# Expert-weight prefetch in the mixture-of-experts block loop: more staging buffers in a new order, expert placement order, and hand-over of the final expert's weights

A Trainium2 kernel in raw Bass, reviewed for correctness before it was run.

## The reference

~~~python
import math
import jax
import jax.numpy as jnp
from jax import lax
import numpy as np
D_MODEL = 1024
BATCH = 1
SEQ = 128
DEPTH = 1
DEC_BATCH = 1
DEC_SEQ = 512
PAST_LEN = 128
GRID_W = 64
RMS_EPS = 1e-6
S5_WIDTH = D_MODEL // 2
S5_GROUP = 16
S5_GROUPS = S5_WIDTH // S5_GROUP
S5_STATE = 64
HG_HEADS = 4
HG_DK = 128
HG_DV = (D_MODEL // 2) // HG_HEADS
HG_WIDTH = HG_HEADS * HG_DV
HG_KW = HG_HEADS * HG_DK
HG_CHUNK = 64
N_EXPERTS = 16
N_GROUPS = 4
EXPERTS_PER_GROUP = N_EXPERTS // N_GROUPS
TOP_K = 2
D_FF = D_MODEL
MOE_BLOCK = 128
IN_COLS = S5_WIDTH + 3 * HG_KW + 2 * HG_WIDTH + 2 * D_MODEL
IN_SPLITS = (S5_WIDTH, S5_WIDTH + HG_KW, S5_WIDTH + 2 * HG_KW, S5_WIDTH + 3 * HG_KW,
             S5_WIDTH + 3 * HG_KW + HG_WIDTH, S5_WIDTH + 3 * HG_KW + 2 * HG_WIDTH,
             S5_WIDTH + 3 * HG_KW + 2 * HG_WIDTH + D_MODEL)
kernel_name = 'hybrid_s5_hgrn2_moe_diffusion_step'
def rmsnorm(x, w):
    xf = x.astype(jnp.float32)
    y = xf * lax.rsqrt(jnp.mean(xf * xf, axis=-1, keepdims=True) + RMS_EPS)
    return y.astype(x.dtype) * w
def adaln(cvec, w_ada, b_ada):
    m = jax.nn.silu(cvec) @ w_ada + b_ada
    return jnp.split(m[:, None, :], 6, axis=-1)
def grid_pos_embed(rows, dtype):
    f32 = jnp.float32
    r = jnp.repeat(jnp.arange(rows, dtype=f32), GRID_W)
    col = jnp.tile(jnp.arange(GRID_W, dtype=f32), rows)
    quarter = D_MODEL // 4
    omega = 1.0 / (10000.0 ** (jnp.arange(quarter, dtype=f32) / quarter))
    def axis_embed(p):
        ang = p[:, None] * omega[None, :]
        return jnp.concatenate([jnp.sin(ang), jnp.cos(ang)], axis=-1)
    return jnp.concatenate([axis_embed(r), axis_embed(col)], axis=-1).astype(dtype)
def s5_scan(bu, lam_bar):
    a = jnp.broadcast_to(lam_bar, bu.shape)
    def combine(e1, e2):
        a1, b1 = e1
        a2, b2 = e2
        return a1 * a2, a2 * b1 + b2
    return lax.associative_scan(combine, (a, bu), axis=1)[1]
def s5_mixer(u, h0, lam_re, lam_im, log_step, b_re, b_im, c_re, c_im, s5_d, w_glu, b_glu):
    f32 = jnp.float32
    bsz, L, _ = u.shape
    uf = u.astype(f32).reshape(bsz, L, S5_GROUPS, S5_GROUP)
    uc = uf.astype(jnp.complex64)
    b_c = lax.complex(b_re.astype(f32), b_im.astype(f32))
    c_c = lax.complex(c_re.astype(f32), c_im.astype(f32))
    total = None
    finals = []
    for d in range(2):
        lam = lax.complex(jnp.minimum(lam_re[d].astype(f32), -1e-4), lam_im[d].astype(f32))
        step = jnp.exp(log_step[d].astype(f32))[:, None]
        lam_bar = jnp.exp(lam * step)
        b_bar = ((lam_bar - 1.0) / lam)[:, :, None] * b_c
        ud = uc if d == 0 else uc[:, ::-1]
        bu = jnp.einsum('blgc,gpc->blgp', ud, b_bar)
        if h0 is not None:
            bu = bu.at[:, 0].add(lam_bar * h0[:, d])
        st = s5_scan(bu, lam_bar)
        finals.append(st[:, -1])
        st = st if d == 0 else st[:, ::-1]
        total = st if total is None else total + st
    y = jnp.einsum('gcp,blgp->blgc', c_c, total).real + s5_d.astype(f32) * uf
    g = jax.nn.gelu(y.reshape(bsz, L, S5_WIDTH))
    out = g * jax.nn.sigmoid(g @ w_glu.astype(f32) + b_glu.astype(f32))
    return out.astype(u.dtype), jnp.stack(finals, axis=1)
def gla_chunked(q, k, v, logf, h0):
    bsz, L, H, _ = q.shape
    dv = v.shape[-1]
    n = L // HG_CHUNK
    def chunks(t):
        return t.reshape(bsz, n, HG_CHUNK, H, t.shape[-1]).transpose(1, 0, 3, 2, 4)
    tri = jnp.tril(jnp.ones((HG_CHUNK, HG_CHUNK), dtype=bool))[:, :, None]
    def step(S, blk):
        qb, kb, vb, gb = blk
        bcum = jnp.cumsum(gb, axis=2)
        rel = bcum[:, :, :, None, :] - bcum[:, :, None, :, :]
        decay = jnp.exp(jnp.where(tri, rel, -jnp.inf))
        att = jnp.einsum('bhtd,bhsd,bhtsd->bhts', qb, kb, decay)
        o = jnp.einsum('bhts,bhsv->bhtv', att, vb) + jnp.einsum('bhtd,bhdv->bhtv', qb * jnp.exp(bcum), S)
        btot = bcum[:, :, -1:]
        S = S * jnp.exp(btot[:, :, 0])[..., None] + jnp.einsum('bhsd,bhsv->bhdv', kb * jnp.exp(btot - bcum), vb)
        return S, o
    S, o = lax.scan(step, h0, (chunks(q), chunks(k), chunks(v), chunks(logf)))
    return o.transpose(1, 0, 3, 2, 4).reshape(bsz, L, H, dv), S
def hgrn2_mixer(q_in, f_fwd, f_bwd, i_in, g_out, h0, lb, norm_w):
    f32 = jnp.float32
    bsz, L, _ = q_in.shape
    q = jax.nn.silu(q_in.astype(f32).reshape(bsz, L, HG_HEADS, HG_DK)) * (HG_DK ** -0.5)
    v = i_in.astype(f32).reshape(bsz, L, HG_HEADS, HG_DV)
    total = None
    finals = []
    for d, f_raw in enumerate((f_fwd, f_bwd)):
        f = lb[d] + (1.0 - lb[d]) * jax.nn.sigmoid(f_raw.astype(f32))
        f = f.reshape(bsz, L, HG_HEADS, HG_DK)
        k, logf = 1.0 - f, jnp.log(f)
        args = (q, k, v, logf) if d == 0 else (q[:, ::-1], k[:, ::-1], v[:, ::-1], logf[:, ::-1])
        s0 = jnp.zeros((bsz, HG_HEADS, HG_DK, HG_DV), f32) if h0 is None else h0[:, d]
        o, S = gla_chunked(*args, s0)
        finals.append(S)
        o = o if d == 0 else o[:, ::-1]
        total = o if total is None else total + o
    o = total * lax.rsqrt(jnp.mean(total * total, axis=-1, keepdims=True) + RMS_EPS)
    o = o.reshape(bsz, L, HG_WIDTH) * norm_w.astype(f32) * jax.nn.silu(g_out.astype(f32))
    return o.astype(q_in.dtype), jnp.stack(finals, axis=1)
def moe_ffn(x, router_w, router_b, w_gate, w_up, w_down):
    f32 = jnp.float32
    n_tok, dm = x.shape
    scores = jax.nn.sigmoid(x.astype(f32) @ router_w.astype(f32))
    sel = (scores + router_b.astype(f32)).reshape(n_tok, N_GROUPS, EXPERTS_PER_GROUP)
    group_score = lax.top_k(sel, 2)[0].sum(-1)
    best = jnp.argmax(group_score, axis=-1)
    in_group = jnp.take_along_axis(sel, best[:, None, None], axis=1)[:, 0]
    _, local = lax.top_k(in_group, TOP_K)
    expert = best[:, None] * EXPERTS_PER_GROUP + local
    wts = jnp.take_along_axis(scores, expert, axis=1)
    wts = wts / jnp.sum(wts, axis=-1, keepdims=True)
    n_slots = n_tok * TOP_K
    flat_e = expert.reshape(-1)
    order = jnp.argsort(flat_e)
    e_sorted = flat_e[order]
    counts = jnp.zeros((N_EXPERTS,), jnp.int32).at[flat_e].add(1)
    padded = (counts + MOE_BLOCK - 1) // MOE_BLOCK * MOE_BLOCK
    pad_end = jnp.cumsum(padded)
    pad_start = pad_end - padded
    raw_start = jnp.cumsum(counts) - counts
    dest = pad_start[e_sorted] + jnp.arange(n_slots, dtype=jnp.int32) - raw_start[e_sorted]
    n_blocks = -(-n_slots // MOE_BLOCK) + N_EXPERTS
    tok = order // TOP_K
    xb = jnp.zeros((n_blocks * MOE_BLOCK, dm), x.dtype).at[dest].set(x[tok])
    blk_expert = jnp.minimum(
        jnp.searchsorted(pad_end, jnp.arange(n_blocks, dtype=jnp.int32) * MOE_BLOCK, side='right'),
        N_EXPERTS - 1)
    def expert_block(args):
        xe, e = args
        return (jax.nn.silu(xe @ w_gate[e]) * (xe @ w_up[e])) @ w_down[e]
    yb = lax.map(expert_block, (xb.reshape(n_blocks, MOE_BLOCK, dm), blk_expert)).reshape(-1, dm)
    y_slot = yb[dest] * wts.reshape(-1)[order][:, None].astype(x.dtype)
    return jax.ops.segment_sum(y_slot, tok, num_segments=n_tok)
def trunk_layer(x, cvec, s5_h0, hg_h0, lb, w_ada, b_ada, norm1_w, norm2_w, w_in,
                lam_re, lam_im, log_step, b_re, b_im, c_re, c_im, s5_d, w_glu, b_glu,
                hg_norm_w, w_br_s5, w_br_hg, w_out, router_w, router_b, w_gate, w_up, w_down):
    shift1, scale1, gate1, shift2, scale2, gate2 = adaln(cvec, w_ada, b_ada)
    h = rmsnorm(x, norm1_w) * (1.0 + scale1) + shift1
    u, q_in, f_fwd, f_bwd, i_in, g_out, gate_s5, gate_hg = jnp.split(h @ w_in, IN_SPLITS, axis=-1)
    y_s5, s5_fin = s5_mixer(u, s5_h0, lam_re, lam_im, log_step, b_re, b_im, c_re, c_im, s5_d, w_glu, b_glu)
    y_hg, hg_fin = hgrn2_mixer(q_in, f_fwd, f_bwd, i_in, g_out, hg_h0, lb, hg_norm_w)
    merged = jax.nn.sigmoid(gate_s5) * (y_s5 @ w_br_s5) + jax.nn.sigmoid(gate_hg) * (y_hg @ w_br_hg)
    x = x + gate1 * (merged @ w_out)
    h = rmsnorm(x, norm2_w) * (1.0 + scale2) + shift2
    bsz, L, _ = x.shape
    ffn = moe_ffn(h.reshape(bsz * L, D_MODEL), router_w, router_b, w_gate, w_up, w_down)
    x = x + gate2 * ffn.reshape(bsz, L, D_MODEL)
    return x, s5_fin, hg_fin
def setup_inputs(seed: int = 0) -> dict:
    key = jax.random.key(seed)
    ks = iter(jax.random.split(key, 40))
    f32 = jnp.float32
    def nrm(shape, scale):
        return scale * jax.random.normal(next(ks), shape, f32)
    G, P = S5_GROUPS, S5_STATE
    n_idx = jnp.arange(P, dtype=f32)
    return {
        'x_prompt': nrm((BATCH, SEQ, D_MODEL), 1.0),
        'x_sample': nrm((DEC_BATCH, DEC_SEQ, D_MODEL), 1.0),
        'state_s5_re': nrm((DEC_BATCH, DEPTH, 2, G, P), 0.3),
        'state_s5_im': nrm((DEC_BATCH, DEPTH, 2, G, P), 0.3),
        'state_hg': nrm((DEC_BATCH, DEPTH, 2, HG_HEADS, HG_DK, HG_DV), 0.3),
        'c': nrm((DEC_BATCH, D_MODEL), 1.0),
        'c_ctx': nrm((D_MODEL,), 1.0),
        'w_ada': nrm((DEPTH, D_MODEL, 6 * D_MODEL), 0.5 * D_MODEL ** -0.5),
        'b_ada': nrm((DEPTH, 6 * D_MODEL), 0.01),
        'norm1_w': 1.0 + nrm((DEPTH, D_MODEL), 0.01),
        'norm2_w': 1.0 + nrm((DEPTH, D_MODEL), 0.01),
        'w_in': nrm((DEPTH, D_MODEL, IN_COLS), D_MODEL ** -0.5),
        's5_lam_re': -0.5 + nrm((DEPTH, 2, G, P), 0.01),
        's5_lam_im': math.pi * n_idx + nrm((DEPTH, 2, G, P), 0.01),
        's5_log_step': jax.random.uniform(next(ks), (DEPTH, 2, G), f32, math.log(1e-3), math.log(1e-1)),
        's5_b_re': nrm((DEPTH, G, P, S5_GROUP), (2 * S5_GROUP) ** -0.5),
        's5_b_im': nrm((DEPTH, G, P, S5_GROUP), (2 * S5_GROUP) ** -0.5),
        's5_c_re': nrm((DEPTH, G, S5_GROUP, P), (2 * P) ** -0.5),
        's5_c_im': nrm((DEPTH, G, S5_GROUP, P), (2 * P) ** -0.5),
        's5_d': nrm((DEPTH, G, S5_GROUP), 0.5),
        's5_w_glu': nrm((DEPTH, S5_WIDTH, S5_WIDTH), S5_WIDTH ** -0.5),
        's5_b_glu': nrm((DEPTH, S5_WIDTH), 0.01),
        'hg_lb_logits': nrm((DEPTH, 2, HG_KW), 0.1),
        'hg_norm_w': 1.0 + nrm((DEPTH, HG_WIDTH), 0.01),
        'w_br_s5': nrm((DEPTH, S5_WIDTH, D_MODEL), S5_WIDTH ** -0.5),
        'w_br_hg': nrm((DEPTH, HG_WIDTH, D_MODEL), HG_WIDTH ** -0.5),
        'w_out': nrm((DEPTH, D_MODEL, D_MODEL), D_MODEL ** -0.5),
        'router_w': nrm((D_MODEL, N_EXPERTS), D_MODEL ** -0.5),
        'router_b': nrm((N_EXPERTS,), 0.01),
        'moe_w_gate': nrm((DEPTH, N_EXPERTS, D_MODEL, D_FF), D_MODEL ** -0.5),
        'moe_w_up': nrm((DEPTH, N_EXPERTS, D_MODEL, D_FF), D_MODEL ** -0.5),
        'moe_w_down': nrm((DEPTH, N_EXPERTS, D_FF, D_MODEL), D_FF ** -0.5),
        'norm_f_w': 1.0 + nrm((D_MODEL,), 0.01),
    }
def reference(x_prompt, x_sample, state_s5_re, state_s5_im, state_hg, c, c_ctx, w_ada, b_ada,
              norm1_w, norm2_w, w_in, s5_lam_re, s5_lam_im, s5_log_step, s5_b_re, s5_b_im,
              s5_c_re, s5_c_im, s5_d, s5_w_glu, s5_b_glu, hg_lb_logits, hg_norm_w, w_br_s5,
              w_br_hg, w_out, router_w, router_b, moe_w_gate, moe_w_up, moe_w_down, norm_f_w):
    f32 = jnp.float32
    probs = jax.nn.softmax(hg_lb_logits.astype(f32), axis=0)
    lower_bounds = jnp.cumsum(probs, axis=0) - probs[0]
    rows = x_sample.shape[1] // GRID_W
    xs = x_sample + grid_pos_embed(rows, x_sample.dtype)[None]
    xp = x_prompt
    new_s5, new_hg = [], []
    for l in range(DEPTH):
        lw = (lower_bounds[l], w_ada[l], b_ada[l], norm1_w[l], norm2_w[l], w_in[l],
              s5_lam_re[l], s5_lam_im[l], s5_log_step[l], s5_b_re[l], s5_b_im[l], s5_c_re[l], s5_c_im[l],
              s5_d[l], s5_w_glu[l], s5_b_glu[l], hg_norm_w[l], w_br_s5[l], w_br_hg[l], w_out[l],
              router_w, router_b, moe_w_gate[l], moe_w_up[l], moe_w_down[l])
        xp, s5_fin, hg_fin = trunk_layer(xp, c_ctx[None], None, None, *lw)
        new_s5.append(s5_fin)
        new_hg.append(hg_fin)
        s5_h0 = lax.complex(state_s5_re[:, l].astype(f32), state_s5_im[:, l].astype(f32))
        xs, _, _ = trunk_layer(xs, c, s5_h0, state_hg[:, l].astype(f32), *lw)
    y_prompt = rmsnorm(xp, norm_f_w)
    y_sample = rmsnorm(xs, norm_f_w)
    s5_all = jnp.stack(new_s5, axis=1)
    new_state_s5_re = s5_all.real.astype(state_s5_re.dtype)
    new_state_s5_im = s5_all.imag.astype(state_s5_im.dtype)
    new_state_hg = jnp.stack(new_hg, axis=1).astype(state_hg.dtype)
    return (y_prompt, y_sample, new_state_s5_re, new_state_s5_im, new_state_hg)
_drawn_inputs = setup_inputs
def setup_inputs(seed=0):
    import zlib
    import numpy as np
    out = dict(_drawn_inputs(seed))
    spreads = {}
    factors = {'state_s5_re': 4.221,
     'state_s5_im': 3.894,
     'state_hg': 25.378,
     'b_ada': 2.894,
     'norm1_w': 5.432,
     'norm2_w': 3.853,
     's5_lam_re': 23.486,
     's5_c_re': 4.122,
     's5_c_im': 4.676,
     's5_w_glu': 3.43,
     's5_b_glu': 8.0,
     'hg_norm_w': 8.0,
     'norm_f_w': 29.385}
    for name, (base, spread) in spreads.items():
        noise = np.random.default_rng([zlib.crc32(name.encode()), seed]).standard_normal(out[name].shape)
        drawn = base * np.exp(spread * noise) if base else spread * noise
        out[name] = jnp.asarray(drawn.astype(out[name].dtype))
    for name, factor in factors.items():
        out[name] = (out[name] * factor).astype(out[name].dtype)
    return out
~~~

## The kernel before

This version passed the check below.

Parts that the change does not touch are left out, as marked.

~~~python
import itertools
import numpy as np
import concourse.bass as bass
from concourse import mybir
from contextlib import ExitStack
F32 = mybir.dt.float32
I32 = mybir.dt.int32
U8 = mybir.dt.uint8
ALU = mybir.AluOpType
ACT = mybir.ActivationFunctionType
AX = mybir.AxisListType
P = 128
D = 1024
KD = D // P
SAMPLE = 512
PROMPT = 128
TOK = SAMPLE + PROMPT
HALF = TOK // 2
CH = TOK // P
SCH = SAMPLE // P
EPS = 1e-6
BLK = 8
NB = TOK // BLK
SB = SAMPLE // BLK
PB = PROMPT // BLK
GROUPS, STATE, GC = 32, 64, 16
PAIRS = GROUPS // 2
SLOT = 2 * 2 * PAIRS
KW = (2 * BLK - 1) * GC
TWO_PI = 6.283185307179586
MAGIC = 12582912.0
HEADS = 4
LEVELS = 7
SMALL_LEVELS = 5
TILE = 32
EXPERTS, EGROUPS, EPG = 16, 4, 4
MB = 64
OVER = (2 * TOK - EXPERTS) // MB
NBLK = EXPERTS + OVER
X_ROWS = (NBLK + 2) * MB
Y_ROWS = NBLK * MB
DFF = 1024
KF = DFF // P
STAGED = 8
T_ADA1, T_U, T_V, T_FF, T_FB, T_Q, T_MERGE = 0, 16, 20, 24, 28, 32, 74
T_ADA2 = (36, 41, 46, 50, 55, 60, 65, 70)
T_GLU = (40, 45)
T_G = (54, 59, 64, 69)
TILES = T_MERGE + 3 * KD
RING = 6
GRP = 4
ADA_LATER = 8
K_STEP = 10
SMALL = {}
_at = 0
for _name, _n in (("lam_re", 32), ("lam_im", 32), ("log_step", 32), ("b_re", 256), ("b_im", 256), ("c_re", 256),
                  ("c_im", 256), ("h0", 64), ("cvec", 16), ("b_ada", 48), ("norm1", 8), ("norm2", 8),
                  ("lb_logits", 8), ("hg_norm", 4), ("b_glu", 4), ("s5_d", 8), ("router_b", 16),
                  ("pos_row", 32), ("pos_col", 256), ("id16", 16), ("count", 64)):
    SMALL[_name] = (_at, _n)
    _at += _n
SMALL_COLS = _at
CONST = {"ident": (0, 128), "ones": (128, 128), "before": (256, 128), "lower": (384, 16), "eps": (400, 1),
         "select": (402, 2), "ident32": (404, 32)}
CONST_COLS = 448
def hybrid_step(nc, x_t, x_rows, pos_rows, small, const, masks, stream, w_out, norm_f, hg_state, router_w,
                w_gate, w_up, w_down, y_rows, s5_new, hg_new):
    ctx = ExitStack()
    with ctx:
        def sem(name):
            return ctx.enter_context(nc.semaphore(name))
        base = nc.sbuf_base
        base = (base + 63) // 64 * 64
        def at(name, offset, shape, dt=F32):
            return nc.alloc_sbuf_tensor_at(name, shape, dt, offset=base + offset)
        top = [0]
        def put(name, shape, dt=F32):
            size = 4 if dt != U8 else 1
# ... lines 79 to 82 left out
            return at(name, here, shape, dt)
        sm = put("small_params", [P, SMALL_COLS])
        cst = put("constants", [P, CONST_COLS])
        mask = put("masks", [P, SMALL_LEVELS, TILE], U8)
# ... lines 87 to 104 left out
        h_t = put("h_t", [P, KD, TOK])
        ring0 = top[0]
        ring = put("weight_ring", [P, RING, KD, P])
        qs0 = top[0]
        q = put("q", [P, HEADS, TOK])
        ff0 = top[0]
# ... lines 111 to 122 left out
        wt = put("toeplitz", [P, 4, 8, P])
        end = top[0]
        top[0] = end + 2048
        ada_rows_b = put("ada_rows_b", [P, GRP * P])
        att_d = put("att_diagonal", [P, CH, HEADS, TILE])
        sig_glu = put("glu_gate", [P, 2, HALF])
        assert base + top[0] <= nc.sbuf_usable_end, (base + top[0], nc.sbuf_usable_end)
        assert base + end <= nc.sbuf_usable_end, (base + end, nc.sbuf_usable_end)
        x_tt = at("x_t_sb", ff0, [P, KD, TOK])
        x_sq = at("x_squared", uf0, [P, KD, TOK])
        mask_f = at("masks_f32", ff0 + 20480, [P, SMALL_LEVELS, TILE])
        rms = at("rms", qs0, [P, 2, HALF])
        u_perm = at("u_permuted", uf0, [P, 4, BLK, NB])
        gpre = [at("g_pre0", w0, [P, 2, PAIRS, BLK, GC]), at("g_pre1", ff0, [P, 2, PAIRS, BLK, GC])]
# ... lines 137 to 139 left out
        g_t = at("gelu_t", gone, [P, 4, TOK])
        ys0 = end - 4 * TOK * 4
        y_s5 = at("y_s5", ys0, [P, 4, TOK])
        qd = [at("q_fwd", pool0, [P, HEADS, TOK]), at("q_bwd", pool0 + 10240, [P, HEADS, TOK])]
# ... lines 144 to 150 left out
        assert pool0 + 61440 + 20480 <= ys0
        g_hg = at("g_out", qs0, [P, HEADS, TOK])
        o_sq = at("o_squared", pool0 + 30720, [P, 2, HEADS, P])
        orms = at("o_rms", pool0 + 34816, [P, 2, HEADS, P])
        o_sb = at("o_sb", pool0 + 38912, [P, HEADS, P])
        y_hg = at("y_hg", pool0 + 20480, [P, HEADS, TOK])
        merged = at("merged", qs0, [P, KD, TOK])
        gates = at("gates", qs0 + 20480, [P, 2, 2, 2, HALF])
        mtmp = at("merge_tmp", qs0 + 30720, [P, 2, HALF])
        diag = at("row_diag", qs0 + 33280, [P, 2, 512])
        a2_row = at("scale2_row", pool0, [P, 2, D])
        b2_row = at("shift2_row", pool0 + 8192, [P, 2, D])
        wo = at("w_out_sb", pool0 + 30720, [P, KD, D])
        xp = at("x_and_pos", pool0 + 63488, [P, 2, 2, D])
        x2 = at("x2", small_end, [P, CH, D])
        g2_row = at("gate2_row", ring0, [P, 2, D])
        nf_row = at("norm_f_row", ring0 + 8192, [P, D])
        g1_row = at("gate1_row", gone, [P, 2, D])
        h2 = at("h2", qs0 + 20480, [P, CH, D])
        h2_t = [at(f"h2_t{c}", ring0 + 12288 + 4096 * c if c < 3 else pool0 + 16384 + 4096 * (c - 3), [P, KD, P])
                for c in range(CH)]
        zero = at("zero", end, [P, 512])
        pick = at("last_tokens", ring0 + 17408, [P, 2, CH, 2, MB])
        pick0 = at("first_tokens", ring0 + 22528, [P, CH, MB])
        pick_t = at("last_tokens_t", qs0, [P, 2, CH, P])
        ada_rows = at("ada_rows", end, [P, GRP * P])
        assert base + end + 2048 <= nc.sbuf_usable_end
        ada_rows1 = [at(f"ada_rows1_{i}", pool0 + 2048 * i, [P, GRP * P]) for i in range(4)]
        ada_rows2 = [ada_rows, ada_rows_b]
        rt = at("router_tiles", gone, [P, 24, CH * EXPERTS])
        rcmp = at("router_compare", gone + 24 * 320, [P, 2, CH * EXPERTS * EPG])
        rint = at("router_ints", gone + 24 * 320 + 2560, [P, 80], I32)
        rw_scaled = at("router_w_scaled", end + 4096, [P, 2, KD, 32])
        rw_shift = at("router_w_shift", end + 6144, [P, KD, 2, EXPERTS])
        rbias = at("router_bias", end + 7168, [P, 2, EXPERTS])
        raw = at("router_raw", end + 7296, [P, CH, EXPERTS])
        part = at("router_parts", end + 7616, [P, 2, P])
        assert end + 7616 + 1024 <= top[0]
        rms2 = at("row_rms", gone + 24 * 320 + 2560 + 320, [P, 8 * CH])
        rw = at("router_w_sb", gone + 24 * 320 + 2560 + 512, [P, KD, EXPERTS])
        assert gone + 24 * 320 + 2560 + 512 + 512 <= small_end
        w_slot = [at(f"expert_w{s}", end - s * 4096, [P, KD, P]) for s in range(3 * KF)]
        x_blk = at("x_block", qs0, [P, D])
        x_blk_t = at("x_block_t", qs0 + 4096, [P, KD, MB])
        act_t = at("act_t", qs0 + 6144, [P, KF, MB])
        y_blk = at("y_block", qs0 + 8192, [P, 512])
        silu = at("silu_tmp", qs0 + 10240, [P, 2, MB])
        y_last = at("y_last", qs0 + 10752, [P, 2, 2, 512])
        got = [at(f"gathered{i}", qs0 + 20480 + i * 4096, [P, D])[:, :] for i in range(4)]
        b_at = SMALL["b_re"][0]
        stage = got + [at("staged0", qs0 + 36864, [P, D])[:, :], at("staged1", end + 4096, [P, D])[:, :], sm[:, b_at:b_at + D],
                 at("staged3", ring0 + 12288, [P, D])[:, :]]
        assert end + 8192 <= top[0] and len(stage) == STAGED and qs0 + 40960 <= end - 23 * 4096
        fin = [at(f"final{i}", pool0 + (10 + i) * 4096, [P, D]) for i in range(CH)]
        fsq = at("final_sq", pool0 + 15 * 4096, [P, D])
        ps = ctx.enter_context(nc.psum_tensor("ps", [P, 8, 512], F32))
        def pair(job):
            n = job % 3
            return ps[:, 2 * n:2 * n + 2, 0:HALF]
        def pair_flat(job):
            n = job % 3
            return ps[:, 2 * n:2 * n + 2, :]
        def bank(job):
            return ps[:, 6 + job % 2, :]
        u_dram = nc.dram_tensor("u_scratch", [4, P, BLK, NB], F32, kind="Internal").ap()
        g_dram = nc.dram_tensor("g_scratch", [GROUPS, GC, BLK, NB], F32, kind="Internal").ap()
        x_sorted = nc.dram_tensor("x_sorted", [X_ROWS, D], F32, kind="Internal").ap()
        y_sorted = nc.dram_tensor("y_sorted", [Y_ROWS, D], F32, kind="Internal").ap()
        small_in = sem("small_in")
        x_in = sem("x_in")
        const_in = sem("const_in")
        masks_in = sem("masks_in")
        tile_in = [sem(f"tile_in{s}") for s in range(RING)]
        tile_used = sem("tile_used")
        y_hg_ready = sem("y_hg_ready")
        wo_in = sem("wo_in")
        hg_out = sem("hg_out")
        xp_in = [sem(f"xp_in{s}") for s in range(2)]
        norm_f_in = sem("norm_f_in")
        x2_ready = sem("x2_ready")
        h2_ready = sem("h2_ready")
        x_scattered = sem("x_scattered")
        gu_in = [sem(f"gu_in{s}") for s in range(KF)]
        dn_in = [sem(f"dn_in{s}") for s in range(KF)]
        stage_in = [sem(f"stage_in{s}") for s in range(STAGED)]
        stage_full = sem("stage_full")
        slot_free = sem("slot_free")
        slot_filled = sem("slot_filled")
        gate_free = sem("gate_free")
        route_ready = sem("route_ready")
# ... lines 241 to 317 left out
        A = {}
# ... lines 319 to 323 left out
        V = {}
# ... lines 325 to 328 left out
        def par(name):
            a, m = SMALL[name]
            return sm[:, a:a + m]
        def con(name):
            a, m = CONST[name]
# ... lines 334 to 338 left out
        TOTAL, DEST = NBLK, NBLK + 1
        START = DEST + 2 * CH
        EXPERT = START + EXPERTS
        LAST2 = EXPERT + EXPERTS
        IN_MERGE = 12
        Y_ZERO = (EXPERTS - 2) * MB
        ZEROED = 16 * ((X_ROWS + P - 1) // P + (Y_ROWS - Y_ZERO + P - 1) // P - 2)
# ... lines 346 to 348 left out
        MID_JOBS = ("Y0 B2 Y1 B3 Y2 Q0 Y3 Q1 Q2 Q3 E0 G0 G1 E1 G2 G3 E2 E3 O0 E4 O1 E5 O2 E6 "
# ... lines 350 to 356 left out
        HEAD_JOBS = "G0 S0 S1 G1 S2 S3 G2 S4 G3".split()
# ... lines 358 to 363 left out
        WO_JOBS = "BIAS W00 R12 W01 R13 W10 R14 W11 R15 W20 W21 S0 W30 W31 S1 W40 W41 S2 S3 S4".split()
# ... lines 365 to 368 left out
        ATT_JOBS = ("D0 D1 S0 N00 N01 S1 N10 N11 N20 N21 S2 N30 N31 S3 N40 N41 S4 N50 N51 S5 N60 N61 N62 S6 "
# ... lines 370 to 372 left out
        TILE_CHUNKS = ((0, 3), (3, CH))
        HALF_CHUNKS = ((0, 2), (2, 4), (4, CH))
        KV_CHUNKS = ((0, 1, 2, SCH), (3, 2, 1, SCH))
# ... lines 376 to 378 left out
        def _(sp):
            sp.dma_start(sm[:, :], small).then_inc(small_in, 16)
            sp.dma_start(x_tt[:, :, :], x_t).then_inc(x_in, 16)
            for s in range(RING):
# ... lines 383 to 401 left out
            def first_expert(slots):
                for n in slots:
                    f, kind = n // 3, n % 3
                    sp.dma_start(w_slot[n][:, :, :], (w_gate, w_up, w_down)[kind][0, f, :, :, :])\
                        .then_inc(dn_in[f] if kind == 2 else gu_in[f], 16)
            sp.wait_ge(zeroed, ZEROED)
            sp.wait_ge(y_zeroed, 32)
            first_expert(range(0, 4))
            for c in range(2, CH):
                sp.wait_ge(x2_ready, c - 1)
                sp.dma_start(xp[:, c % 2, 0, :], x_rows[c, :, :]).then_inc(xp_in[c % 2], 16)
                if c < SCH:
                    sp.dma_start(xp[:, c % 2, 1, :], pos_rows[c, :, :]).then_inc(xp_in[c % 2], 16)
            sp.wait_ge(for_dve, wo_job("W41") + 1)
            first_expert(range(9, 18))
            sp.wait_ge(x2_ready, CH)
            first_expert(range(4, 9))
            sp.wait_ge(h2_ready, CH)
            first_expert(range(21, 24))
            sp.wait_ge(act_took, h2_job("L", CH - 1) + 1)
            first_expert(range(18, 21))
            sp.wait_ge(x_scattered, 16 * 2 * CH)
            sp.dma_start(x_blk[0:MB, :], x_sorted[MB:2 * MB, :]).then_inc(x_blk_in, 16)
            sp.wait_ge(route_ready, 1)
            sp.wait_ge(xt_done, 1)
            def next_expert(n, staged):
                b = sp.value_load(rint[0:1, bass.ds(n + START, 1)], min_val=0, max_val=NBLK)
                e = sp.value_load(rint[0:1, bass.ds(n + EXPERT, 1)], min_val=0, max_val=EXPERTS - 1)
                for s in range(staged):
                    sp.wait_ge(slot_filled, n * STAGED + (s + 1 - STAGED))
                    sp.dma_start(stage[s], (w_gate, w_up)[s % 2][bass.ds(e, 1), s // 2, :, :, :]
                                 .rearrange("a p k c -> p (a k c)")).then_inc(stage_in[s], 16)
                sp.wait_ge(gu_done, b * KF + (staged // 2 + 1))
                sp.sem_inc(gate_free, 1)
                for f in range(staged // 2, KF):
                    if f > staged // 2:
                        sp.wait_ge(gu_done, b * KF + (f + 1))
                    sp.dma_start(w_slot[3 * f][:, :, :], w_gate[bass.ds(e, 1), f, :, :, :]
                                 .rearrange("a p k c -> p (a k) c")).then_inc(gu_in[f], 16)
                    sp.dma_start(w_slot[3 * f + 1][:, :, :], w_up[bass.ds(e, 1), f, :, :, :]
                                 .rearrange("a p k c -> p (a k) c")).then_inc(gu_in[f], 16)
                for f in range(KF):
                    sp.wait_ge(down_done, b * KF + (f + 1))
                    sp.dma_start(w_slot[3 * f + 2][:, :, :], w_down[bass.ds(e, 1), f, :, :, :]
                                 .rearrange("a p k c -> p (a k) c")).then_inc(dn_in[f], 16)
            with sp.Fori(1, EXPERTS - 1) as n:
                next_expert(n, STAGED)
            with sp.Fori(EXPERTS - 1, EXPERTS) as n:
                next_expert(n, 0)
            for f in range(STAGED // 2):
                sp.wait_ge(gu_in[f], 64)
                sp.sem_inc(slot_filled, 2)
            for c in range(CH):
                sp.wait_ge(fin_ready, c + 1)
                sp.dma_start(y_rows[c, :, :], fin[c][:, :]).then_inc(out_done, 16)
            sp.wait_ge(out_done, 16 * CH)
            sp.wait_ge(s5_out, 16)
        def dest(c, j):
            return rint[:, DEST + CH * j + c:DEST + 1 + CH * j + c]
        def toeplitz(eng, which, loaded):
            for s in which:
                lo = (BLK - 1 - s) * GC
                for r in range(4):
                    eng.dma_start(wt[s * GC:(s + 1) * GC, r, :, :],
                                  kc[r * 32:r * 32 + GC, :, lo:lo + P]).then_inc(loaded, 16)
        @block.gpsimd
        def _(pool):
            steps = [0]
            def done(ins):
                steps[0] += 1
                ins.then_inc(pool_step, 1)
                pool.wait_ge(pool_step, steps[0])
            pool.wait_ge(masks_in, 16)
            nc.gpsimd.tensor_copy(mask[:, :, :], mask_f[:, :, :]).then_inc(mask_ready, 1)
            pool.wait_ge(mask_ready, 1)
            pool.wait_ge(act_took, A["u"] + 4)
            pool.dma_start(u_dram.rearrange("m p s b -> p m (s b)"),
                           u_perm[:, :, :, :].rearrange("p m s b -> p m (s b)")).then_inc(u_stored, 16)
            pool.wait_ge(u_stored, 16)
            u_src = u_dram.rearrange("m p s b -> (m p) s b").rearrange("(g c) s b -> s c g b", c=GC)
            for s in range(BLK):
                pool.dma_start(uf[s * GC:(s + 1) * GC, :, :], u_src[s, :, :, :]).then_inc(u_loaded, 16)
            done(nc.gpsimd.memset(zero[:, :], 0.0))
            for r in range(0, X_ROWS, P):
                n = min(P, X_ROWS - r)
                pool.dma_start(x_sorted[r:r + n, :].rearrange("r (h d) -> r h d", h=2), bc(zero[0:n, :], 1, 2))\
# ... lines 488 to 509 left out
            pool.dma_start(st[:, 1, SCH - 1, :, :], hg_state[1, :, :, :].rearrange("h d v -> d h v"))\
                .then_inc(hg0_in, 16)
            pool.wait_ge(states_ready, 1)
            for d in range(2):
                pool.dma_start(hg_new[d, :, :, :].rearrange("h d v -> d h v"), st[:, d, SCH, :, :])\
                    .then_inc(hg_out, 16)
            pool.dma_start(rw[:, :, :], router_w).then_inc(rw_in, 16)
            pool.wait_ge(zeroed, ZEROED)
            pool.wait_ge(dest_ready, 1)
            pool.wait_ge(h2_ready, CH)
            for c in range(CH):
                for j in range(2):
                    pool.indirect_dma_start(out=x_sorted, out_offset=bass.IndirectOffsetOnAxis(ap=dest(c, j), axis=0),
                                            in_=h2[:, c, :], in_offset=None).then_inc(x_scattered, 16)
            pool.wait_ge(route_ready, 1)
            pool.sem_inc(y_copied, 1)
            for f in range(STAGED // 2):
                pool.wait_ge(gu_in[f], 32)
                pool.sem_inc(slot_filled, 2)
            with pool.Fori(1, EXPERTS - 1) as n:
                b = pool.value_load(rint[0:1, bass.ds(n + START, 1)], min_val=0, max_val=NBLK)
                for s in range(STAGED):
                    f = s // 2
                    pool.wait_ge(stage_in[s], n * 16)
                    pool.sem_inc(stage_full, 1)
                    if s % 2 == 0:
                        pool.wait_ge(gu_done, b * KF + (f + 1))
                        pool.sem_inc(slot_free, 1)
                    nc.gpsimd.tensor_copy(w_slot[3 * f + s % 2][:, :, :].rearrange("p k c -> p (k c)"), stage[s])\
                        .then_inc(slot_filled, 1)
            stored = pool.value_load(rint[0:1, LAST2:LAST2 + 1], min_val=EXPERTS - 2, max_val=NBLK - 2)
            pool.wait_ge(y_stored, stored * 32 + 32)
            pool.sem_inc(blocks_done, 1)
            pool.wait_ge(blocks_done, 1)
            for c in range(CH):
                if c >= 2:
                    pool.wait_ge(got_used, c - 1)
                for j in range(2):
                    pool.indirect_dma_start(out=got[2 * (c % 2) + j], out_offset=None, in_=y_sorted,
                                            in_offset=bass.IndirectOffsetOnAxis(ap=dest(c, j), axis=0))\
                        .then_inc(got_in[c], 16)
        @block.scalar
        def _(act):
            eps = con("eps")
            act.wait_ge(small_in, 16)
            act.wait_ge(c_zeroed, 1)
            nc.scalar.activation(csil[:, :, 0:2], par("cvec").rearrange("p (k v) -> p k v", v=2), ACT.Silu)\
                .then_inc(c_ready, 1)
            nc.scalar.activation(lt[:, 2, :], par("log_step"), ACT.Exp).then_inc(step_ready, 1)
            act.wait_ge(lb_sub, 1)
            nc.scalar.activation(lb[:, :], lb[:, :], ACT.Exp).then_inc(lb_exp, 1)
            def take(job, out, func, src=None, **kw):
                act.wait_ge(for_act, job + 1)
                nc.scalar.activation(out, pair(job) if src is None else src, func, **kw).then_inc(act_took, 1)
            def take_rows(job, out, count):
                take(job, out[:, 0:count * P], ACT.Copy, pair_flat(job)[:, 0, 0:count * P])
            act.wait_ge(x_ready, 1)
            nc.scalar.activation(x_sq[:, :, :], x_tt[:, :, :], ACT.Square).then_inc(sq_ready, 1)
            take_rows(RAW1[0], ada_rows1[0], GRP)
            act.wait_ge(angle_ready, 1)
            nc.scalar.activation(lt[:, 3, :], lt[:, 8, :], ACT.Exp)
            nc.scalar.activation(lt[:, 6, :], lt[:, 4, :], ACT.Sin)
            nc.scalar.activation(lt[:, 7, :], lt[:, 4, :], ACT.Sin, scale=0.5).then_inc(sin_ready, 1)
            take_rows(RAW1[1], ada_rows1[1], GRP)
            act.wait_ge(const_in, 16)
            act.wait_ge(for_act, A["ss1"] + 1)
            nc.scalar.activation(rms[:, :, :], pair(A["ss1"]), ACT.Ln, scale=1.0 / D, bias=eps).then_inc(rms_log, 1)
            act.wait_ge(rms_log, 1)
            nc.scalar.activation(rms[:, :, :], rms[:, :, :], ACT.Exp, scale=-0.5).then_inc(rms_ready, 1)
            act.wait_ge(rms_ready, 1)
            act.sem_inc(act_took, 1)
            take_rows(RAW1[2], ada_rows1[2], GRP)
            take_rows(RAW1[3], ada_rows1[3], GRP)
# ... lines 583 to 768 left out
            act.wait_ge(y_zeroed, 32)
            act.sem_inc(y_stored, 32)
            act.wait_ge(xt_done, 1)
            copy_x()
# ... lines 773 to 811 left out
        def _(dve):
# ... lines 813 to 853 left out
            li = par("lam_im")
            done(vec.tensor_scalar(lr, par("lam_re"), -1e-4, None, ALU.min))
            dve.wait_ge(step_ready, 1)
            note(vec.tensor_tensor(tt, lr, step, ALU.mult))
            done(vec.tensor_tensor(ang, li, step, ALU.mult))
            done(vec.tensor_scalar(kk, ang, 1.0 / TWO_PI, MAGIC, ALU.mult, ALU.add))
            done(vec.tensor_scalar(kk, kk, MAGIC, None, ALU.subtract))
            for part in (6.28125, 0.0019340515136718750, 1.2556659146e-06):
                done(vec.scalar_tensor_tensor(ang, kk, -part, ang, ALU.mult, ALU.add))
            vec.tensor_scalar(ang, ang, 3.1415925, -3.1415925, ALU.min, ALU.max).then_inc(angle_ready, 1)
            dve.wait_ge(lb_exp, 1)
            done(vec.reciprocal(lb1[:, :], lb[:, :]))
# ... lines 866 to 884 left out
            for ri in range(2):
# ... lines 886 to 888 left out
                note(vec.tensor_scalar(aimp[:, :].rearrange("p (d r g) -> p d r g", d=2, r=2)[:, :, ri, :],
                                       lam8[:, 1, :].rearrange("p (d g) -> p d g", d=2), 1.0 if ri else -1.0, None,
                                       ALU.mult))
            nr = mag
            note(vec.tensor_scalar(nr, pw[:, 1, 0, :], -1.0, None, ALU.add))
            note(vec.tensor_tensor(den, lr, lr, ALU.mult))
            done(vec.tensor_tensor(tt, li, li, ALU.mult))
# ... lines 896 to 1048 left out
            def take_diagonal():
                for a, (c0, c1) in enumerate(TILE_CHUNKS):
# ... lines 1051 to 1053 left out
                    took(vec.scalar_tensor_tensor(att_d[:, c0:c1, :, :].rearrange("p c h t -> p (c h) t"),
                                                  compact(job, c1 - c0), float(P) ** -0.5, bc(con("ident32"), 1, n),
                                                  ALU.mult, ALU.mult), job)
            def take_small(level):
# ... lines 1058 to 1107 left out
            for m in range(HEADS):
                dve.wait_ge(act_took, q_job(m) + 1)
                for d in range(2):
                    last = vec.scalar_tensor_tensor(qd[d][:, m, :], q[:, m, :], float(P) ** -0.5, (ff, fb)[d][:, m, :],
                                                    ALU.mult, ALU.mult)
                    if m == HEADS - 1:
# ... lines 1114 to 1180 left out
            ROWS = ((g1_row, mod[:, 16:24, :]), (a2_row, scale2[:, :, :]), (b2_row, mod[:, 24:32, :]),
# ... lines 1182 to 1268 left out
            ranks(rt[:, N_RANK, :].rearrange("p (g j) -> p g j", j=EPG), sel, CH * EGROUPS)
            done(vec.tensor_scalar(rt[:, N_RANK, :], rt[:, N_RANK, :], 1.5, None, ALU.is_lt))
            done(vec.tensor_tensor(rt[:, N_T1, :], rt[:, N_SEL, :], rt[:, N_RANK, :], ALU.mult))
            done(vec.tensor_reduce(rt[:, N_GS, 0:20], rt[:, N_T1, :].rearrange("p (g j) -> p g j", j=EPG), AX.X, ALU.add))
            ranks(rt[:, N_GR, 0:20].rearrange("p (g j) -> p g j", j=EGROUPS),
                  rt[:, N_GS, 0:20].rearrange("p (g j) -> p g j", j=EGROUPS), CH)
            done(vec.tensor_scalar(rt[:, N_GR, 0:20], rt[:, N_GR, 0:20], 0.5, None, ALU.is_lt))
            vec.tensor_tensor(rt[:, N_M, :].rearrange("p (g j) -> p g j", j=EPG),
                              rt[:, N_RANK, :].rearrange("p (g j) -> p g j", j=EPG), bc(rt[:, N_GR, 0:20], 2, EPG),
# ... lines 1278 to 1281 left out
            done(vec.reciprocal(rt[:, N_D5, 0:5], rt[:, N_D5, 0:5]))
            done(vec.tensor_tensor(tile3(N_W), tile3(N_W), bc(rt[:, N_D5, 0:5], 2, EXPERTS), ALU.mult))
            job = V["prefix"]
            dve.wait_ge(for_dve, job + 1)
            pre = bank(job)
            note(vec.tensor_copy(rt[:, N_T2, :], pre[:, 80:160]))
            took(vec.tensor_copy(rt[:, N_POS, :], pre[:, 0:80]), job)
            settle()
            for c in range(1, CH):
                if c == 1:
                    done(vec.tensor_copy(tile3(N_CAR)[:, 1, :], tile3(N_T2)[:, 0, :]))
                else:
                    done(vec.tensor_tensor(tile3(N_CAR)[:, c, :], tile3(N_CAR)[:, c - 1, :], tile3(N_T2)[:, c - 1, :],
                                           ALU.add))
            note(vec.tensor_tensor(rt[:, N_CNT, 0:16], tile3(N_CAR)[:, CH - 1, :], tile3(N_T2)[:, CH - 1, :], ALU.add))
            done(vec.tensor_tensor(tile3(N_POS)[:, 1:, :], tile3(N_POS)[:, 1:, :], tile3(N_CAR)[:, 1:, :], ALU.add))
            note(vec.tensor_tensor(pick0[:, :, :], bc(par("count")[:, 0:MB], 1, CH), bc(tile3(N_POS)[:, :, 0], 2, MB),
                                   ALU.is_equal))
            settle()
            vec.tensor_tensor(pick0[:, :, :], pick0[:, :, :], bc(tile3(N_M)[:, :, 0], 2, MB), ALU.mult)\
                .then_inc(pick0_ready, 1)
            cnt, ov, inc, ob, start, after = (rt[:, n, 0:16] for n in (N_CNT, N_OV, N_INC, N_OB, N_START, N_AFTER))
            more = TOK // MB - 1
            over = rcmp[:, 0, 0:EXPERTS * more].rearrange("p (e j) -> p e j", e=EXPERTS)
            done(vec.tensor_scalar(ov, cnt, 1.0 / MB, None, ALU.mult))
            done(vec.tensor_tensor(over, bc(ov, 2, more), bc(par("count")[:, 1:1 + more], 1, EXPERTS), ALU.is_gt))
            done(vec.tensor_reduce(ov, over, AX.X, ALU.add))
            place, key, turn = (rt[:, N_GR, 20 + 16 * j:36 + 16 * j] for j in range(3))
            ids = par("count")[:, 0:EXPERTS]
            sq1, sq2 = (rcmp[:, j, 0:EXPERTS * EXPERTS].rearrange("p (e o) -> p e o", e=EXPERTS) for j in range(2))
            done(vec.scalar_tensor_tensor(key, cnt, float(EXPERTS), ids, ALU.mult, ALU.add))
            done(vec.memset(key[:, 0:1], -1.0))
            done(vec.tensor_tensor(sq1, bc(key, 2, EXPERTS), bc(key, 1, EXPERTS), ALU.is_gt))
            done(vec.tensor_reduce(place, sq1, AX.X, ALU.add))
            note(vec.tensor_scalar(turn, place, -2.0, float(2 * EXPERTS), ALU.mult, ALU.add))
            done(vec.tensor_scalar(place, place, 2.0, -1.0, ALU.mult, ALU.add))
            done(vec.tensor_tensor(place, place, turn, ALU.min))
            done(vec.tensor_scalar(place, place, 0.0, None, ALU.max))
            done(vec.tensor_tensor(sq1, bc(place, 2, EXPERTS), bc(place, 1, EXPERTS), ALU.is_gt))
            done(vec.tensor_tensor(sq1, sq1, bc(ov, 1, EXPERTS), ALU.mult))
            done(vec.tensor_reduce(ob, sq1, AX.X, ALU.add))
            done(vec.tensor_tensor(start, ob, place, ALU.add))
            note(vec.scalar_tensor_tensor(after, start, 1.0, ov, ALU.add, ALU.add))
            done(vec.scalar_tensor_tensor(tile3(N_ROW), bc(start, 1, CH), float(MB), tile3(N_POS), ALU.mult, ALU.add))
            big = float(1 << 20)
            done(vec.tensor_scalar(rt[:, N_T1, :], rt[:, N_M, :], -big, big, ALU.mult, ALU.add))
            note(vec.tensor_tensor(rt[:, N_A, :], rt[:, N_ROW, :], rt[:, N_T1, :], ALU.add))
            done(vec.tensor_tensor(rt[:, N_B, :], rt[:, N_ROW, :], rt[:, N_M, :], ALU.mult))
            note(vec.tensor_reduce(rt[:, N_D5, 0:5], tile3(N_A), AX.X, ALU.min))
            done(vec.tensor_reduce(rt[:, N_D5, 5:10], tile3(N_B), AX.X, ALU.max))
            for j, n in enumerate((N_A, N_B)):
                done(vec.tensor_tensor(tile3(n), tile3(n), bc(rt[:, N_D5, 5 * j:5 * j + 5], 2, EXPERTS), ALU.is_equal))
                done(vec.tensor_tensor(rt[:, n, :], rt[:, n, :], rt[:, N_W, :], ALU.mult))
                done(vec.tensor_reduce(rt[:, N_GS, 20 + 5 * j:25 + 5 * j], tile3(n), AX.X, ALU.add))
            vec.tensor_copy(rint[:, DEST:DEST + 2 * CH], rt[:, N_D5, 0:10]).then_inc(dest_ready, 1)
            own = bc(par("count")[:, 0:NBLK], 2, EXPERTS)
            r1 = rcmp[:, :, :].rearrange("p a n -> p (a n)")[:, 0:NBLK * EXPERTS].rearrange("p (j e) -> p j e", j=NBLK)
            done(vec.tensor_tensor(r1, own, bc(after, 1, NBLK), ALU.is_ge))
            done(vec.tensor_reduce(rt[:, N_T1, 0:NBLK], r1, AX.X, ALU.add))
            note(vec.tensor_copy(rint[:, 0:NBLK], rt[:, N_T1, 0:NBLK]))
            done(vec.tensor_tensor(sq2, bc(ids, 2, EXPERTS), bc(place, 1, EXPERTS), ALU.is_equal))
            done(vec.tensor_tensor(sq1, sq2, bc(start, 1, EXPERTS), ALU.mult))
            note(vec.tensor_reduce(turn, sq1, AX.X, ALU.add))
            done(vec.tensor_tensor(sq2, sq2, bc(ids, 1, EXPERTS), ALU.mult))
            done(vec.tensor_reduce(key, sq2, AX.X, ALU.add))
            done(vec.tensor_reduce(ob[:, 0:1], after, AX.X, ALU.max))
            note(vec.tensor_copy(rint[:, TOTAL:TOTAL + 1], ob[:, 0:1]))
            note(vec.tensor_copy(rint[:, EXPERT:EXPERT + EXPERTS], key))
            done(vec.tensor_scalar(rint[:, START:START + EXPERTS], turn, -1.0, None, ALU.add))
            note(vec.tensor_scalar(rint[:, LAST2:LAST2 + 1], ob[:, 0:1], -2.0, None, ALU.add))
            done(vec.tensor_scalar(rt[:, N_D5, 10:11], ob[:, 0:1], float(-MB), float(2 * MB), ALU.mult, ALU.add))
            vec.nop().then_inc(route_ready, 1)
            slots = bc(par("count")[:, 0:MB], 1, CH)
            hit1, hit2 = (rcmp[:, j, :].rearrange("p (c t) -> p c t", c=CH) for j in range(2))
            def last_places():
                done(vec.tensor_tensor(rt[:, N_A, 0:10], rt[:, N_D5, 0:10],
                                       rt[:, N_D5, 10:11].broadcast_to((P, 10)), ALU.add))
                note(vec.tensor_scalar(rt[:, N_A, 10:20], rt[:, N_A, 0:10], float(-MB), None, ALU.add))
            def last_hits(u):
                settle()
# ... lines 1362 to 1370 left out
            def add_gathered(n):
                c, part = n // 4, n % 4
                cv = 0 if c < SCH else 1
                j = part % 2
                row = got[2 * (c % 2) + j]
                if part == 0:
                    dve.wait_ge(got_in[c], 32)
# ... lines 1378 to 1386 left out
            def take_last(u, cv):
                for half in range(2):
                    rows = slice(MB * half, MB * half + MB)
                    last = vec.tensor_tensor(y_last[rows, u, cv, :], ps[rows, 4, :],
                                             g2_row[rows, cv, 512 * half:512 * half + 512], ALU.mult)
                last.then_inc(y_last_ready, 1)
# ... lines 1393 to 1446 left out
        def _(pe):
# ... lines 1448 to 1896 left out
            with pe.Fori(0, NBLK) as i:
                with pe.If(i < blocks):
# ... lines 1899 to 1910 left out
                    for f in range(KF):
                        if f < STAGED // 2:
                            pe.wait_ge(slot_filled, e * STAGED + (2 * f + 2))
                        else:
                            pe.wait_ge(gu_in[f], e * 32 + 32)
                        if f >= 2:
                            pe.wait_ge(prod_ready, i * KF + f - 1)
# ... lines 1918 to 1939 left out
            def add_last(c, u):
                cv = 0 if c < SCH else 1
                pe.wait_ge(y_last_ready, 2 * u + cv + 1)
                for half in range(2):
                    rows = slice(MB * half, MB * half + MB)
                    last = mm(ps[:, 2 * (c % 2) + half, :], pick_t[rows, u, c, :], y_last[rows, u, cv, :],
                              start=(u == 0), stop=(u == 1))
                return last
# ... lines 1948 to 1958 left out
def _constants():
# ... lines 1960 to 1967 left out
    cst[:, 404:436] = np.tile(np.eye(TILE), (P // TILE, 1))
    masks = np.zeros((P, SMALL_LEVELS, TILE), np.float32)
    s, t = np.arange(P)[:, None] % TILE, np.arange(TILE)[None, :]
    for l in range(SMALL_LEVELS):
        half = 1 << l
        masks[:, l] = (s // (2 * half) == t // (2 * half)) & (s // half != t // half)
    return cst, masks
def _positions():
# ... lines 1976 to 1978 left out
    def embed(n):
        ang = np.arange(n, dtype=np.float32)[:, None] * omega[None, :].astype(np.float32)
        return np.concatenate([np.sin(ang), np.cos(ang)], axis=-1).astype(np.float32)
    row, col = embed(SAMPLE // grid_w), embed(grid_w)
    full = np.concatenate([np.repeat(row, grid_w, axis=0), np.tile(col, (SAMPLE // grid_w, 1))], axis=-1)
    return row, col, full
def kernel(**inputs):
# ... lines 1986 to 2000 left out
    fill("lam_im", by_state(a["s5_lam_im"][0]))
    fill("log_step", by_state(np.broadcast_to(a["s5_log_step"][0][:, :, None], (2, GROUPS, STATE))))
    fill("b_re", by_pair(a["s5_b_re"][0]))
    fill("b_im", by_pair(a["s5_b_im"][0]))
# ... lines 2005 to 2019 left out
    fill("s5_d", sd.reshape(P, 8))
    fill("router_b", a["router_b"][None, :])
    fill("pos_row", row.T.reshape(4, P, 8).transpose(1, 0, 2).reshape(P, 32))
    fill("pos_col", col.T.reshape(4, P, 64).transpose(1, 0, 2).reshape(P, 256))
    fill("id16", np.tile(np.concatenate([np.eye(GC), np.zeros((GC, GC))]), (4, 1)))
    fill("count", np.arange(64)[None, :])
    ada = _tiles(a["w_ada"][0], 48)
    w_in = _tiles(a["w_in"][0], 40)
# ... lines 2028 to 2055 left out
    for name, x in ins.items():
        x = np.ascontiguousarray(x)
        arrays["in_" + name] = x
        args.append(nc.dram_tensor("in_" + name, x.shape, mybir.dt.from_np(x.dtype), kind="ExternalInput").ap())
    for name, shape in outs.items():
        args.append(nc.dram_tensor("out_" + name, shape, F32, kind="ExternalOutput").ap())
# ... lines 2062 to 2066 left out
    hg = np.asarray(r.results[0]["out_hg_new"])
    return (y[SAMPLE:][None], y[:SAMPLE][None], s5[0][None, None], s5[1][None, None], hg[None, None])
~~~

## The change

The change stages ten of the sixteen gate and up tiles of the next expert instead of eight, so that less weight traffic waits for the tensor engine to release a slot. The two extra buffers come from `y_last`, which holds nothing until the final two blocks, and the gather buffers move to the end of the list. The final expert's directly loaded tiles are announced on `slot_filled` before its down tiles are loaded, so its first matmuls can start sooner. Expert placement is reworked so that a large expert follows the first one, with small and large still alternating.

~~~diff
--- before.py
+++ after.py
@@ -40,9 +40,9 @@
 X_ROWS = (NBLK + 2) * MB
 Y_ROWS = NBLK * MB
 DFF = 1024
 KF = DFF // P
-STAGED = 8
+STAGED = 10
 T_ADA1, T_U, T_V, T_FF, T_FB, T_Q, T_MERGE = 0, 16, 20, 24, 28, 32, 74
 T_ADA2 = (36, 41, 46, 50, 55, 60, 65, 70)
 T_GLU = (40, 45)
 T_G = (54, 59, 64, 69)
@@ -197,10 +197,11 @@
         silu = at("silu_tmp", qs0 + 10240, [P, 2, MB])
         y_last = at("y_last", qs0 + 10752, [P, 2, 2, 512])
         got = [at(f"gathered{i}", qs0 + 20480 + i * 4096, [P, D])[:, :] for i in range(4)]
         b_at = SMALL["b_re"][0]
-        stage = got + [at("staged0", qs0 + 36864, [P, D])[:, :], at("staged1", end + 4096, [P, D])[:, :], sm[:, b_at:b_at + D],
-                 at("staged3", ring0 + 12288, [P, D])[:, :]]
+        y_last_rows = y_last[:, :, :, :].rearrange("p u v n -> p (u v n)")
+        stage = [at("staged0", end + 4096, [P, D])[:, :], sm[:, b_at:b_at + D], at("staged2", ring0 + 12288, [P, D])[:, :],
+                 y_last_rows[:, 0:D], y_last_rows[:, D:2 * D], at("staged5", qs0 + 36864, [P, D])[:, :]] + got
         assert end + 8192 <= top[0] and len(stage) == STAGED and qs0 + 40960 <= end - 23 * 4096
         fin = [at(f"final{i}", pool0 + (10 + i) * 4096, [P, D]) for i in range(CH)]
         fsq = at("final_sq", pool0 + 15 * 4096, [P, D])
         ps = ctx.enter_context(nc.psum_tensor("ps", [P, 8, 512], F32))
@@ -439,19 +440,20 @@
                     sp.dma_start(w_slot[3 * f][:, :, :], w_gate[bass.ds(e, 1), f, :, :, :]
                                  .rearrange("a p k c -> p (a k) c")).then_inc(gu_in[f], 16)
                     sp.dma_start(w_slot[3 * f + 1][:, :, :], w_up[bass.ds(e, 1), f, :, :, :]
                                  .rearrange("a p k c -> p (a k) c")).then_inc(gu_in[f], 16)
+                if staged == 0:
+                    for f in range(STAGED // 2):
+                        sp.wait_ge(gu_in[f], 64)
+                        sp.sem_inc(slot_filled, 2)
                 for f in range(KF):
                     sp.wait_ge(down_done, b * KF + (f + 1))
                     sp.dma_start(w_slot[3 * f + 2][:, :, :], w_down[bass.ds(e, 1), f, :, :, :]
                                  .rearrange("a p k c -> p (a k) c")).then_inc(dn_in[f], 16)
             with sp.Fori(1, EXPERTS - 1) as n:
                 next_expert(n, STAGED)
             with sp.Fori(EXPERTS - 1, EXPERTS) as n:
                 next_expert(n, 0)
-            for f in range(STAGED // 2):
-                sp.wait_ge(gu_in[f], 64)
-                sp.sem_inc(slot_filled, 2)
             for c in range(CH):
                 sp.wait_ge(fin_ready, c + 1)
                 sp.dma_start(y_rows[c, :, :], fin[c][:, :]).then_inc(out_done, 16)
             sp.wait_ge(out_done, 16 * CH)
@@ -540,8 +542,9 @@
             stored = pool.value_load(rint[0:1, LAST2:LAST2 + 1], min_val=EXPERTS - 2, max_val=NBLK - 2)
             pool.wait_ge(y_stored, stored * 32 + 32)
             pool.sem_inc(blocks_done, 1)
             pool.wait_ge(blocks_done, 1)
+            pool.wait_ge(slot_filled, (EXPERTS - 1) * STAGED)
             for c in range(CH):
                 if c >= 2:
                     pool.wait_ge(got_used, c - 1)
                 for j in range(2):
@@ -1312,12 +1315,11 @@
             done(vec.scalar_tensor_tensor(key, cnt, float(EXPERTS), ids, ALU.mult, ALU.add))
             done(vec.memset(key[:, 0:1], -1.0))
             done(vec.tensor_tensor(sq1, bc(key, 2, EXPERTS), bc(key, 1, EXPERTS), ALU.is_gt))
             done(vec.tensor_reduce(place, sq1, AX.X, ALU.add))
-            note(vec.tensor_scalar(turn, place, -2.0, float(2 * EXPERTS), ALU.mult, ALU.add))
-            done(vec.tensor_scalar(place, place, 2.0, -1.0, ALU.mult, ALU.add))
+            note(vec.tensor_scalar(turn, place, -2.0, float(2 * EXPERTS - 1), ALU.mult, ALU.add))
+            done(vec.tensor_scalar(place, place, 2.0, None, ALU.mult))
             done(vec.tensor_tensor(place, place, turn, ALU.min))
-            done(vec.tensor_scalar(place, place, 0.0, None, ALU.max))
             done(vec.tensor_tensor(sq1, bc(place, 2, EXPERTS), bc(place, 1, EXPERTS), ALU.is_gt))
             done(vec.tensor_tensor(sq1, sq1, bc(ov, 1, EXPERTS), ALU.mult))
             done(vec.tensor_reduce(ob, sq1, AX.X, ALU.add))
             done(vec.tensor_tensor(start, ob, place, ALU.add))
~~~

## The check

The check is the build for the chip, then a run in the instruction-level simulator with its race detector on. The run must end, and the outputs must be finite and agree with the reference within bounds. The ways it can end:

A. it passes
B. a data race: two accesses to the same memory (SBUF, PSUM or DRAM) that nothing orders, a PSUM bank conflict among them
C. a semaphore race: a wait that different increments can meet, or an increment or clear that is not ordered with a wait and can change what the wait sees
D. deadlock or hang: instructions wait on each other for ever, whether the build finds the cycle, the simulator stops, or the run times out
E. NaN or inf turns up in an output or on the way
F. wrong values: finite, but they differ from the reference by more than the check allows
G. a read of memory that was never written or still holds another tile's data, or an access out of bounds
H. the build refuses the kernel: no space, an operand or instruction that the hardware rules do not allow, or a check of the builder such as low-precision accumulation
I. the chip stops the program with an error

## The review, before the run

**Staging space.** `y_last` is 2·2·512 fp32, or 8192 bytes, at qs0+10752 to qs0+18944. It lies above `silu_tmp` (ends at 10752) and below `got` (starts at 20480). Its two halves are each `[P, D]`. The list has 6+4 = 10 entries, matching the assert. The `sm` slice is exactly b_re to c_im, 1024 columns.

**First write of stage 3 and 4 (n = 1).** The visible earlier occupants of these bytes include `ff` and then `merged`, which the w_out matmuls read. SP has passed `sp.wait_ge(x2_ready, CH)` and `xt_done` by then, and x2 depends on those matmuls. The other stage addresses were already staged under the same SP waits. Only their position in the list changes. h2 is released by `x_scattered` and `xt_done`.

**`y_last` against staging.** Staging ends with n = 14. The earliest write by `take_last` is for block total-2, which belongs to place 14 or 15, since every expert has at least one block. PE needs `slot_filled` ≥ 14·10+10 = 150 before finishing gate/up there, so all ten Pool copies have completed. The order is Pool copy, `slot_filled`, PE, DVE.

**`got` against staging.** `y_stored` covers only blocks up to total-3, which may precede place 14. The new `pool.wait_ge(slot_filled, (EXPERTS - 1) * STAGED)` waits for 150 and closes that gap before the gathers write.

**`slot_filled` counts.**
- Pool's opening loop adds 2 for each of f = 0..4, giving 10.
- Experts 1..14 add 140, giving 150.
- SP adds 10 for expert 15, giving 160.
- PE at e = 15 waits for 152 to 160.
- SP's reuse wait, `n * STAGED + (s + 1 - STAGED)`, is s+1 at n = 1, which Pool's opening loop meets, and 130+s+1 at n = 14, which is the previous expert's copy of the same stage.

**Two incrementers of `slot_filled`.** SP's increments come after waits on `gu_done` through b·8+8 for the last block of place 14. PE reached that only after seeing 150. SP therefore cannot help meet Pool's or PE's wait for 150.

**`gu_in`.** For f < 5 there are 32 from the first expert and 32 from the last, so 64 means all landed. For f ≥ 5 there are 32 per expert, matching `e * 32 + 32`.

**Slots 12 and 13.** These now belong to Pool. It waits `gu_done ≥ b*KF+5` at s = 8 before overwriting them. The final SP load of them follows PE's use of Pool's copy.

**Deadlock.** The moved waits on `gu_in ≥ 64` depend only on gate/up DMAs already issued. Those needed `gu_done` of the preceding expert, whose down tiles were loaded in the previous SP iteration. The delayed down loads are needed only by the next expert, so no cycle forms. Pool's new wait is on its own earlier copies.

**Placement.** place = min(2r, 31-2r). Ranks 0..7 give 0, 2, …, 14, and ranks 8..15 give 15, 13, …, 1, a full permutation. Expert 0 has key -1, hence rank 0 and place 0, so the clamp at zero is not needed. Keys cnt·16+id are distinct, and all values are small exact integers. `turn` is written from the old `place` before the in-place doubling, and `done` follows, as before. START, EXPERT and the block owners derive from `place` generically.

**Final buffers.** `fin` and `fsq` may overlap weight slots. The code that writes `fin` is not shown. If it follows the last-block sums, every slot load has been consumed by then.

**Numerics.** The matmuls per token are unchanged; only block positions move.

**Least trust.** The place deserving the least trust is the reuse of `y_last`, because some aliases are declared in omitted lines. Next is the register product with 10, where the visible multipliers were powers of two. Two more semaphores are also needed.

A 87%, B 5%, C 2%, D 2%, E 0.5%, F 1%, G 0.5%, H 1.5%, I 0.5%
Forecast: A

## The result

The version passed the check. It also gave the right result on a Trainium2 chip.

## An earlier try

An earlier version of this change failed with a data race:

~~~text
RaceCondition: Single-core race (core 0)
WRITE(gathered0_179) without proper synchronization with prior op READ(gathered0_179) which is Pool instruction #266, but this WRITE is only synchronized with Pool instructions through #261. The current op is SDMA packets on SWDGE queue 0 (qPoolDynamic) engines 0,1,2,3,4,5,6,7,8,9,10,11,12,13,14,15 (#123 on engine 0).
Prior Instruction I-856 :  PL TensorCopy out=[dt.float32@expert_w9_158_set:[[1024, 128], [1, 1024]]] in=[dt.float32@gathered0_179_set:[[1024, 128], [1, 1024]]]  update:S[slot_filled]++1
Current Instruction I-890 :  PL DMACopy out=[dt.float32@gathered0_179_set:[[1024, 128], [1, 1024]]] in=[dt.float32@y_sorted_set:[[1024, 2240], [1, 1024]], dt.int32@router_ints_141_set+36:[[80, 128], [1, 1]], R[Pool_last_index_888]] queue=qPoolDynamic mode=Copy oob_is_err=True cce_op=AluOpType.bypass single_packet=False ant_dge_precooked=False  update:S[got_in0]+=16
~~~

From that version to this one:

~~~diff
--- before.py
+++ after.py
@@ -537,18 +537,19 @@
                     if s % 2 == 0:
                         pool.wait_ge(gu_done, b * KF + (f + 1))
                         pool.sem_inc(slot_free, 1)
                     nc.gpsimd.tensor_copy(w_slot[3 * f + s % 2][:, :, :].rearrange("p k c -> p (k c)"), stage[s])\
                         .then_inc(slot_filled, 1)
             stored = pool.value_load(rint[0:1, LAST2:LAST2 + 1], min_val=EXPERTS - 2, max_val=NBLK - 2)
             pool.wait_ge(y_stored, stored * 32 + 32)
             pool.sem_inc(blocks_done, 1)
             pool.wait_ge(blocks_done, 1)
+            pool.wait_ge(slot_filled, (EXPERTS - 1) * STAGED)
             for c in range(CH):
                 if c >= 2:
                     pool.wait_ge(got_used, c - 1)
                 for j in range(2):
                     pool.indirect_dma_start(out=got[2 * (c % 2) + j], out_offset=None, in_=y_sorted,
                                             in_offset=bass.IndirectOffsetOnAxis(ap=dest(c, j), axis=0))\
                         .then_inc(got_in[c], 16)
         @block.scalar
         def _(act):
~~~

## Which parts matter

Each of these was run through the same check:

- the change without its part at lines 443 to 443 (from `for f in range(KF):`) of the kernel before: deadlocked ("DeadlockException: Deadlock detected! / simulate(): machine quiescent with 43 timeline(s) still parked — deadlock: /   core 0 I-1422: parked on SemWait { wait: SyncWait { sync_type: semaphore, id: 151, ant_name: Some("gu_done"), wait_mode: sem_ge_reg, wait_value: None, wait_reg: Some("Activation_tmp_1419") }, receive_overhead_ns: 8 }")
- the change without its part at lines 451 to 453 (from `for f in range(STAGED // 2):`) of the kernel before: passed the check
- the change without its part at lines 544 to 544 (from `for c in range(CH):`) of the kernel before: failed with a data race ("RaceCondition: Single-core race (core 0) / WRITE(gathered0_179) without proper synchronization with prior op READ(gathered0_179) which is Pool instruction #266, but this WRITE is only synchronized with Pool instructions through #261. The current op is SDMA packets on SWDGE queue 0 (qPoolDynamic) engines 0,1,2,3,4,5,6,7,8,9,10,11,12,13,14,15 (#123 on engine 0). / Prior Instruction I-856 :  PL TensorCopy out=[dt.float32@expert_w9_158_set:[[1024, 128], [1, 1024]]] in=[dt.float32@gathered0_179_set:[[1024, 128], [1, 1024]]]  update:S[slot_filled]++1")

## Why

**Gathers over the staging buffers.** `got` now ends the `stage` list, so `got[0]` is stage 6 and feeds `w_slot[9]`. At n = 14 Pool copies it with `.then_inc(slot_filled, 1)`. After the loop, Pool's queue issues indirect DMAs that write the same bytes.

`pool.wait_ge(y_stored, stored * 32 + 32)` counts the 32 added by `act.sem_inc(y_stored, 32)` and then covers blocks up to total-3. When places 14 and 15 hold one block each, block total-3 belongs to place 13, so that wait does not cover the n = 14 copy that reads `got[0]`. `pool.wait_ge(slot_filled, (EXPERTS - 1) * STAGED)` waits for 150, which is 10 opening increments plus 14·10 copies.

The earlier try and the run without this line decide the point. Both failed with the gather's WRITE to `gathered0_179` against the READ by the copy into `expert_w9_158`. The kernel before had `got` as stages 0 to 3, had no such wait, and passed. Moving the buffers to the last copies or the new placement may have exposed it; neither was run alone. Why synchronisation reached exactly "#261" is not settled.

**Two incrementers of `slot_filled`.** SP adds 10 for place 15. Those additions come after its waits on `gu_done` up to `b * KF + (f + 1)` with f = 7, where b is the last block of place 14. PE passed that block's `pe.wait_ge(slot_filled, e * STAGED + (2 * f + 2))` at f = 4, which is 150. SP's increments therefore cannot stand in for Pool's copies. Had SP announced its tiles before those waits, the 150 could have been met early (not run).

**The moved announcement.** PE needs 152 to 160 for place 15, and Pool supplies only 150. In code order, SP's block `if staged == 0:` stands after the final gate and up loads and before the down loads. In the PE loop the `slot_filled` wait stands ahead of that block's later gate and up work.

Without SP's block, PE at place 15 would wait for 152 with nothing left to raise the count. An engine waiting for a later `gu_done` then waits on PE. The run without the block deadlocked, and the printed waiter is parked on `gu_done` through `Activation_tmp_1419`. The print does not show PE's own wait, so that link comes from the counts.

The run that kept the old loop after the Fori as well passed. Those waits for 64 were already met, and the 10 extra increments come after the last value any shown wait needs. Removing it is tidying. The old position alone with ten stages was not run.

**`y_last` as stages 3 and 4.** It spans qs0+10752 to qs0+18944, between `silu_tmp` and `got`. `take_last` writes it only for the last two blocks, which belong to place 14 or 15. PE must see 144 and 146 at f = 1 and f = 2 of place 14, and 150 at f = 4, before those results exist. Hence Pool's n = 14 reads precede the DVE write. Using it for the final expert too could have broken this where place 15 holds one block (not run).

**Slots 12 and 13.** For n = 1 to 14 these passed from SP to Pool together. SP's direct loads start at `staged // 2`, now 5 for those experts and 0 for the final one, and Pool's wait at s = 8 is `b * KF + 5`. PE's test `f < STAGED // 2` follows the same constant.

**Placement.** place = min(2r, 31-2r). Ranks 0 to 7 give the even places and ranks 8 to 15 give 15, 13, …, 1, a permutation. With 32 kept beside 2r, rank 8 would give 16 and the even places 2 to 14 would repeat. With the old -1 kept and the clamp removed, expert 0 would get -1. Neither was run, and the placement was not run separately from the staging.

The evidence covers the draws that were run; other distributions of tokens over experts rest on the counts above.

## On a chip

This version also gave the right result on a Trainium2 chip, but such a run does not show every interleaving of Pool's copies, PE and the DMAs. The Trainium skill's page "GPSIMD Engine Reference" says that consecutive Pool instructions are no barrier between the Q7 cores and that an instruction's completion holds back only what waits on its semaphore, which supports the added wait on `slot_filled`. For other token distributions nothing is shown.

## The review in hindsight

The forecast was right. The step that decided it was "`y_stored` covers only blocks up to total-3, which may precede place 14", followed by "waits for 150 and closes that gap before the gathers write". The earlier try and the run without that line failed at this spot, in the conflict that sentence describes.

The check that SP's increments cannot help meet the 150 was also needed, because a second incrementer could have hollowed out the wait. The count to 160 for place 15 agrees with the deadlock seen when SP's block is left out.

The ranking of trust concerned what the printed code left open, and no run shows it wrong, but it did not point at the place the runs bear on. "The place deserving the least trust is the reuse of `y_last`" and "the register product with 10" were placed first, while the only race seen in the printed runs lay in the moved `got` buffers. The review had closed that place correctly but did not mark it as a point on which the change hangs. The shift of `got` from stages 0 to 3 to stages 6 to 9 showed that its reads were now among the last copies before the gathers.

## What to carry to other kernels

When staging buffers are reordered, list for each buffer the last reader in the last trip and the next writer after the loop, and find the wait that covers exactly that reader; an order that held for early stages need not hold for late ones. A DMA issued from the queue of the engine that read the buffer still needs a wait that covers that read, or an explicit drain. When a semaphore has two incrementers and a wait must be met by the first one's increments alone, show that the second cannot add before the first has finished, and count that all increments together reach the last wait.
